# A change to a kernel

A Trainium2 kernel in raw Bass. Each change is traced through the code before it is run; then its result is given, and at the end why.

## The inputs

From the reference program:

~~~python
D_MODEL = 1024
BATCH = 1
SEQ = 512
DEPTH = 1
DEC_BATCH = 8
DEC_SEQ = 4
PAST_LEN = 4096
PAGE_SIZE = 128
MIX_WIDTH = 2 * D_MODEL
SSD_WIDTH = MIX_WIDTH // 2
SSD_HEAD_DIM = 64
SSD_HEADS = SSD_WIDTH // SSD_HEAD_DIM
SSD_GROUPS = 2
SSD_STATE = 64
SSD_CHUNK = 128
SSD_CONV_DIM = SSD_WIDTH + 2 * SSD_GROUPS * SSD_STATE
LRU_WIDTH = MIX_WIDTH - SSD_WIDTH
LRU_BLOCKS = 16
LRU_BLOCK_DIM = LRU_WIDTH // LRU_BLOCKS
LRU_C = 8.0
CONV_W = 4
IN_PROJ_DIM = SSD_WIDTH + SSD_CONV_DIM + SSD_HEADS + 2 * LRU_WIDTH
PEER_HEADS = 8
PEER_KEYS = 128
PEER_EXPERTS = PEER_KEYS * PEER_KEYS
PEER_TOPK = 16
PEER_QDIM = 256
PEER_HALF = PEER_QDIM // 2
PEER_BLOCK = 256
PLE_DIM = 256
EPS = 1e-6
kernel_name = 'hymba_ssd_rglru_peer_step'
~~~

The reference program's inputs, by name, type and shape:

~~~text
x_prompt: float32 [1, 512, 1024]
x_sample: float32 [8, 4, 1024]
state_ssd: float32 [1, 8, 16, 64, 64]
state_ssd_conv: float32 [1, 8, 3, 1280]
state_lru: float32 [1, 8, 1024]
state_lru_conv: float32 [1, 8, 3, 1024]
p_prompt: float32 [1, 1, 512, 256]
p_sample: float32 [1, 8, 4, 256]
norm_mix: float32 [1, 1024]
w_in: float32 [1, 1024, 4368]
conv_ssd_w: float32 [1, 4, 1280]
conv_ssd_b: float32 [1, 1280]
dt_bias: float32 [1, 16]
a_log: float32 [1, 16]
d_skip: float32 [1, 16]
norm_ssd: float32 [1, 1024]
conv_lru_w: float32 [1, 4, 1024]
conv_lru_b: float32 [1, 1024]
w_rgate: float32 [1, 16, 64, 64]
b_rgate: float32 [1, 1024]
w_igate: float32 [1, 16, 64, 64]
b_igate: float32 [1, 1024]
lru_lambda: float32 [1, 1024]
norm_lru: float32 [1, 1024]
w_out: float32 [1, 2048, 1024]
norm_ffn: float32 [1, 1024]
peer_wq: float32 [1, 1024, 2048]
peer_keys: float32 [1, 8, 2, 128, 128]
peer_u: float32 [1, 16384, 1024]
peer_v: float32 [1, 16384, 1024]
norm_ple_gate: float32 [1, 1024]
w_ple_gate: float32 [1, 1024, 1024]
w_ple_proj: float32 [1, 256, 1024]
norm_ple_out: float32 [1, 1024]
norm_final: float32 [1024]
~~~

## The kernel

This version passes the check below. Parts that the changes do not touch are left out, as marked.

~~~python
import concourse.bass as bass
from concourse import mybir
from contextlib import ExitStack
F32 = mybir.dt.float32
F32R = mybir.dt.float32r
BF16 = mybir.dt.bfloat16
U32 = mybir.dt.uint32
ALU = mybir.AluOpType
ACT = mybir.ActivationFunctionType
AX = mybir.AxisListType
ds = bass.ds
P = 128
D = 1024
ND = D // P
NP = 512
NB, LB = 8, 4
T = NP + NB * LB
HT = T // 2
CW = 4
NH, HD, NS, NG = 16, 64, 64, 2
HG = NH // NG
NC = NP // P
NXS = (D + 2 * NG * NS) // P
NXC = NXS + ND
PADP = CW - 1 + NP
PADT = PADP + NB * (CW - 1 + LB)
NCV = PADT - (CW - 1)
EPS = 1e-6
PH, PK, TK = 8, 128, 16
NDB = NC
DT = NP - P
NIT = 2 * PH + PK
HEAD_AT = [0, 6, 12, 18, 34, 40, 46, 52]
LOOK = [29, 63]
QITEM = [n + 2 * s for n in HEAD_AT for s in range(2)]
UITEM = [m for m in range(NIT) if m not in QITEM]
GTK = 32
NGB = DT // GTK
NU = DT // 4
NCD = 80
GCOL = NDB * 64 + TK
IDC = 160
XL0, GA0, ZZ0, XB0, OL0, OS0 = 1, 9, 17, 25, 35, 43
NW = OS0 + ND
# ... lines 45 to 50 stand in the diff
for _name, _n in [("norm_mix", ND), ("conv_w", CW * NXC), ("conv_b", NXC), ("norm_ssd", ND), ("b_r", ND),
                  ("b_i", ND), ("lam", ND), ("norm_lru", ND), ("norm_ffn", ND), ("norm_plg", ND),
                  ("norm_plo", ND), ("norm_fin", ND), ("d_skip", ND)]:
    COLS[_name] = _at
    _at += _n
NCOL = _at
def halves(ap):
    return ap.rearrange("p (h n) -> p h n", h=2)
def plan(nc, start, *specs):
    r = []
    for name, shape, dt in specs:
        n = 2 if dt == BF16 else 4
        for s in shape[1:]:
            n *= s
        assert start + n <= nc.sbuf_usable_end, (name, start, n)
        r.append(nc.alloc_sbuf_tensor_at(name, shape, dt, offset=start))
        start += (n + 31) // 32 * 32
    return r, start
class Shared:
    def __init__(self, nc, ctx):
        self.nc, self.ctx, self.named = nc, ctx, {}
        base = (nc.sbuf_base + 63) // 64 * 64
        (self.h, self.ident, self.ones, self.par, self.epsc), self.free = plan(
            nc, base, ("h", [P, ND, T], F32), ("ident", [P, P], F32), ("ones", [P, P], F32),
            ("par", [P, NCOL], F32), ("epsc", [P, 1], F32))
        self.free = (self.free + 63) // 64 * 64
        self.PS = ctx.enter_context(nc.psum_tensor("PS", [P, 8, 512], F32))
    def sem(self, name):
        if name not in self.named:
            self.named[name] = self.ctx.enter_context(self.nc.semaphore(name))
        return self.named[name]
    def pair(self, s, m=P):
        return self.PS[0:m, 2 * s:2 * s + 2, 0:HT]
    def col(self, name, i, n=1):
        c = COLS[name]
        return self.par[:, c + i:c + i + n]
    def norm_act(self, a, r, src, sq, rstd, ready=None, more=0):
        S = self.sem
        for k in range(ND):
            if r * ND + k >= 2:
                a.wait_ge(S("sq_free"), r * ND + k - 1)
            if ready:
                a.wait_ge(S(ready), more + k + 1)
            a.activation(sq[:, k % 2, :], src[:, k, :], ACT.Square).then_inc(S("sq_ready"), 1)
        a.wait_ge(S("sq_free"), (r + 1) * ND)
        if r >= 1:
            a.wait_ge(S("normed"), r * ND)
        a.activation(halves(rstd[:, :]), self.pair(3), ACT.Sqrt, scale=1.0 / D, bias=self.epsc[:, 0:1]
                     ).then_inc(S("root"), 1)
    def norm_pe(self, pe, r, sq):
        S = self.sem
        for k in range(ND):
            pe.wait_ge(S("sq_ready"), r * ND + k + 1)
            for q in range(2):
                m = pe.matmul(self.pair(3)[:, q, :], self.ones[:, :], sq[:, k % 2, q * HT:(q + 1) * HT],
                              start=(k == 0), stop=(k == ND - 1))
            m.then_inc(S("sq_free"), 1)
    def norm_dve(self, v, r, src, dst, g, rstd):
        S = self.sem
        v.wait_ge(S("root"), r + 1)
        v.reciprocal(rstd[:, :], rstd[:, :]).then_inc(S("rst"), 1)
        v.wait_ge(S("rst"), r + 1)
        for k in range(ND):
            v.scalar_tensor_tensor(out=dst[:, k, :], in0=src[:, k, :], scalar=self.col(g, k), in1=rstd[:, :],
                                   op0=ALU.mult, op1=ALU.mult).then_inc(S("normed"), 1)
class Ring:
    def __init__(self, nc, sh, uw, vn, start):
        self.S, self.uw, self.vn = sh.sem, uw, vn
        (self.Rw, self.Rh, self.Rl), self.end = plan(
            nc, start, ("Rw", [P, 4, D], F32), ("Rh", [P, 4, D], F32R), ("Rl", [P, 4, D], F32R))
    def load(self, sp, m):
        q = m % 4
# ... lines 123 to 129 stand in the diff
        a.wait_ge(self.S("rw%d" % q), 16 * (m // 4 + 1))
        if m >= 4:
            a.wait_ge(self.S("wmm"), m - 3)
        a.copy(self.Rh[:, q, :], self.Rw[:, q, :]).then_inc(self.S("rhi"), 1)
    def lo(self, v, m):
        q = m % 4
        v.wait_ge(self.S("rhi"), m + 1)
        v.tensor_tensor(self.Rl[:, q, :], self.Rw[:, q, :], self.Rh[:, q, :].bitcast(F32), ALU.subtract
                        ).then_inc(self.S("rlo"), 1)
def mixer(nc, sh, ring, x, wm, par, head, w_rg, w_ig, conv_in, s0, lru0, ssd_p, ssd_s, conv_o, lru_o):
    S, PS, pair, col = sh.sem, sh.PS, sh.pair, sh.col
    h, ident, ones, epsc, par_sb = sh.h, sh.ident, sh.ones, sh.epsc, sh.par
    SL = ND * T * 4
    def at(name, offset, shape, dt=F32):
        return nc.alloc_sbuf_tensor_at(name, shape, dt, offset=offset)
    def after(offset, size):
        return offset + (size + 63) // 64 * 64
    (xl, gg, sq, cin, cout, mask, mask2, TM, nacm, lv, lo_), A2 = plan(
        nc, sh.free, ("xl", [P, ND, T], F32), ("gg", [P, ND, T], F32), ("sq", [P, 2, T], F32),
        ("cin", [P, NXC, NB, CW - 1], F32), ("cout", [P, NXC, 27], F32), ("mask", [P, P], F32),
        ("mask2", [2 * 32, 32], F32), ("TM", [P, 3, NC, NH], F32), ("nacm", [P, NC, NH], F32),
        ("lv", [P, 7, ND], F32), ("lo", [P, ND, 1 + NB], F32))
    assert A2 <= sh.free + RING_AT
    A2 = sh.free + RING_AT
    AT = A2 + 2 * SL
    A3 = AT + 2 * SL
    (Wr, Whi, Wlo), A4 = plan(nc, A3, ("Wr", [P, 2, ND, P], F32), ("Whi", [P, 2, ND, P], F32R),
                              ("Wlo", [P, 2, ND, P], F32R))
    A5 = A4 + SL
    A6 = A5 + NXS * T * 4
    A7 = after(A6, 4 * PADT * 4)
    (Btok, rstd, AZ, l0, lt, spl, hv, segm, smS, eS, selJ, gmask, dec), end = plan(
        nc, A7, ("Btok", [P, NC, P], F32), ("rstd", [P, T], F32), ("AZ", [NH, 3, 2, 32], F32),
        ("l0", [P, ND, NB], F32), ("lt", [P, 4, NB], F32), ("spl", [P, 2, ND], F32), ("hv", [NH, 4], F32),
        ("segm", [64, NB], F32), ("smS", [64, 3, HG], F32), ("eS", [64, HG], F32), ("selJ", [NH, HG], F32),
        ("gmask", [NH, NG], F32), ("dec", [P, NC, HG], F32))
    xn = at("xn", A2 + SL, [P, ND, T])
    xhi = at("xhi", A2, [P, ND, T], F32R)
    xlo = at("xlo", A2 + SL, [P, ND, T], F32R)
    ylh = at("ylh", sh.free, [P, ND, T], F32R)
    yll = at("yll", sh.free + SL, [P, ND, T], F32R)
    ig = at("ig", AT, [P, ND, T])
    av = at("av", AT + SL, [P, 4, T])
    th = at("th", AT + SL + SL // 2, [P, 4, T])
    rg = at("rg", A5, [P, ND, T])
    dtw = at("dtw", A5, [NH, 6, T])
    smask = at("smask", A5 + 6 * T * 4, [NH, T])
    wr = at("wr", A4, [P, ND, P])
    wi = at("wi", A4 + 4096, [P, ND, P])
    dts, acs, eacs, wts = [at(nm, A4 + 8192 + q * T * 4, [NH, T]) for q, nm in
                           enumerate(("dts", "acs", "eacs", "wts"))]
    sz = at("sz", A4, [P, ND, T])
    xs = at("xs", A5, [P, NXS, T])
    xpad = at("xpad", A6, [P, 2, PADT])
    ctmp = at("ctmp", A6 + (2 * PADT * 4 + 31) // 32 * 32, [P, 2, PADT])
    (XZ, CZ, BZ, Ls, xdS, yoS, t1, CBs, CBm), _ = plan(
        nc, AT, ("XZ", [P, ND, 64], F32), ("CZ", [P, NB * 64 + 64], F32), ("BZ", [P, 64], F32),
        ("Ls", [64, HG, 32], F32), ("xdS", [64, HG * HD], F32), ("yoS", [64, HG * HD], F32),
        ("t1", [P, ND, 32], F32), ("CBs", [64, 32], F32), ("CBm", [P, NC, NG, P], F32))
    LA = AT + 14976
# ... lines 190 to 208 left out
    acsd = nc.dram_tensor("acsd", [NC, NH, P], F32, kind="Internal").ap()
    eacd = nc.dram_tensor("eacd", [NC, NH, P], F32, kind="Internal").ap()
    acss = nc.dram_tensor("acss", [NH, 32], F32, kind="Internal").ap()
    eacss = nc.dram_tensor("eacss", [NH, 32], F32, kind="Internal").ap()
# ... lines 213 to 218 left out
    def sync(sp):
# ... lines 220 to 223 left out
        def spread(dst, src, parts, sem):
            sp.dma_start(dst, src.partition_broadcast(parts)).then_inc(S(sem), 16)
# ... lines 226 to 237 left out
        for n in range(2, NW):
# ... lines 239 to 245 left out
            if n == 12:
                sp.wait_ge(S("spa"), 9)
                for dst, dss, src in ((acsd, acss, acs), (eacd, eacss, eacs)):
                    sp.dma_start(dst.rearrange("c h l -> h c l"), src[:, 0:NP].rearrange("h (c l) -> h c l", c=NC)
                                 ).then_inc(S("acd"), 16)
                    sp.dma_start(dss, src[:, NP:T]).then_inc(S("acd"), 16)
# ... lines 252 to 361 left out
    def tensor(pe):
        def pair_free(n):
# ... lines 364 to 366 left out
            elif i is not None:
# ... lines 368 to 416 left out
        def token_scalars():
# ... lines 418 to 420 left out
            for q, src in enumerate((acs, dts, wts)):
                for c in range(NC):
                    pe.transpose(PS[:, 4, (q * NC + c) * NH:(q * NC + c + 1) * NH], src[:, chunk(c)],
# ... lines 424 to 427 left out
        def sums(r, k, src):
            pe.wait_ge(S("sq_ready"), r * ND + k + 1)
            for q in range(2):
                m = pe.matmul(pair(3)[:, q, :], ones[:, :], src[:, q * HT:(q + 1) * HT],
# ... lines 432 to 579 left out
    def scalar(a):
# ... lines 581 to 634 left out
        def square(r, k, dst, src):
            a.activation(dst, src, ACT.Square).then_inc(S("sq_ready"), 1)
# ... lines 637 to 657 left out
        for n in range(1, NW + 1):
            p = n - 1
            i = conv_of(p)
            if i is not None:
# ... lines 662 to 711 left out
            if n == 18:
                a.preload_act_table(ACT.Gelu_apprx_tanh)
                for q in range(2):
                    a.wait_ge(S("gze"), ND)
                    a.activation(gg[:, 4 * q:4 * q + 4, :], gg[:, 4 * q:4 * q + 4, :], ACT.Gelu_apprx_tanh
# ... lines 717 to 797 left out
    def vector(v):
# ... lines 799 to 869 left out
        def state_in(c):
            for b in range(2):
                v.wait_ge(S("tr"), 2 * c + b + 1)
                src = PS[:, 6 + b, :].rearrange("p (j d) -> p j d", j=HG)
                for dst, q in ((xdt, 1), (xw, 2)):
                    v.tensor_tensor(dst[:, b * 512:(b + 1) * 512].rearrange("p (j d) -> p j d", j=HG), src,
# ... lines 876 to 964 left out
        for n in range(1, NW + 1):
            p = n - 1
            i = conv_of(p)
            if i is not None:
# ... lines 969 to 973 left out
            if n == 40:
                v.wait_ge(S("tr"), 2 * NC + 1)
                src = PS[0:64, 7, :].rearrange("p (j d) -> p j d", j=HG)
                for dst, q in ((xdS, 1), (xwS, 2)):
                    v.tensor_tensor(dst[:, :].rearrange("p (j d) -> p j d", j=HG), src,
# ... lines 979 to 1038 left out
            if n == 8:
# ... lines 1040 to 1043 left out
                for q, src in enumerate((acs, dts, wts)):
                    for g in range(NG):
                        v.tensor_scalar(AZ[:, q, g, :], src[:, NP:T], gmask[:, g:g + 1], None, ALU.mult
# ... lines 1047 to 1135 left out
                v.wait_ge(S("sad"), 4)
                v.tensor_tensor(xs[:, 0:ND, NP:T], t1[:, :, :], sz[:, 0:ND, NP:T], ALU.mult).then_inc(S("sad"), 1)
                for part in range(2):
                    for k in range(ND):
                        ssd_lo(k, part)
            if n == 43:
                v.wait_ge(S("ymm"), NC + 1)
                v.wait_ge(S("abs"), 64)
                v.tensor_tensor(s0s[:, :, :, :], s0s[:, :, :, :],
                                ces[:, :, LB - 1:32:LB].unsqueeze(3).broadcast_to([P, HG, NB, HD]), ALU.mult
                                ).then_inc(S("s0d"), 1)
                v.wait_ge(S("s0d"), 1)
            if n == OS0 + 1:
                recip(2, rstdB[:, :])
                v.sem_inc(S("normed"), ND)
            if OS0 < n <= OS0 + 4:
                sample_add(2 * (n - OS0 - 1))
                sample_add(2 * (n - OS0 - 1) + 1)
            if n >= OS0 + 1:
                if n >= OS0 + 3:
                    square_add(n - OS0 - 2)
                ssd_add(n - OS0 - 1)
            if n == NW - 1:
                for m in range(3):
                    ring.lo(v, m)
        ring.lo(v, 3)
    return sync, pool, tensor, scalar, vector
def experts(nc, sh, ring, keys, vn, un, early):
    S, PS, pair, h, ident = sh.sem, sh.PS, sh.pair, sh.h, sh.ident
    def after_mixer(e):
        for name, n in (("mm", NW), ("ose", 2 * ND), ("out_s", 16 * 3), ("sp_out", 16), ("root", 4)):
            e.wait_ge(S(name), n)
    (gd, dots, coef, idxU, xtok, Xh, Xl), R0 = plan(
        nc, sh.free, ("gd", [P, IDC], F32), ("dots", [P, IDC], F32), ("coef", [P, IDC], F32), ("idxU", [P, IDC], U32),
        ("xtok", [P, D], F32), ("Xh", [P, ND, T], F32R), ("Xl", [P, ND, T], F32R))
    assert R0 <= sh.free + RING_AT
    Rh, Rl = ring.Rh, ring.Rl
    (Ab, ug, yacc, yaccS, xtokS, fold), R0 = plan(
        nc, ring.end, ("Ab", [P, 4, DT], F32), ("ug", [P, 4, D], F32), ("yacc", [P, D], F32), ("yaccS", [P, D], F32),
        ("xtokS", [P, D], F32), ("fold", [P, 32], F32))
    sh.yaccS, sh.fold = yaccS, fold
    (rstd, qT, kT, tk, tkS, tr, cand, crep, m16, i16, b16, p16), R1 = plan(
        nc, R0, ("rstd_f", [P, T], F32),
        ("qT", [P, 2, T], F32), ("kT", [P, 2 * PH, PK], F32), ("tk", [P, 2, NDB, 2, PK], F32),
        ("tkS", [P, 2, 2, PK], F32), ("tr", [P, NDB + 1, 2, PK], F32), ("cand", [P, NDB + 1, NCD], F32),
        ("crep", [P, NDB + 1, NCD], F32), ("m16", [P, NDB + 1, 2, TK], F32), ("i16", [P, NDB + 1, 2, TK], U32),
        ("b16", [P, NDB + 1, TK], F32), ("p16", [P, NDB + 1, TK], U32))
    (xf,), R2 = plan(nc, R1, ("xf", [P, ND, T], F32))
    (pos, best, itop, itopS, E, tu_u, tu, ab, ij0, gm), e_ = plan(
        nc, R1, ("pos", [P, GCOL], U32), ("best", [P, GCOL], F32), ("itop", [P, NDB, 2, TK, 4], BF16),
        ("itopS", [P, 2, TK], BF16), ("E", [P, 2, TK, 64], BF16), ("tu_u", [P, 2, GCOL], U32),
        ("tu", [P, 5, GCOL], F32), ("ab", [P, 2, GCOL], BF16), ("ij0", [P, 2, 80], F32), ("gm", [P, 2, 17], F32))
    (gs, ijg, iota, iotaX), _ = plan(
        nc, max(R2, e_), ("gs", [P, NDB - 1, 3, P], F32), ("ijg", [P, 3, DT], F32), ("iota", [P, PK], F32),
        ("iotaX", [P, TK, 64], BF16))
    (Aoh, Boh, stg, Asq, ijn), g_ = plan(
        nc, R0, ("Aoh", [P, 4, 4, PK], F32), ("Boh", [P, 2, 8, PK], F32), ("stg", [P, 2, PK, GTK], F32), ("Asq", [P, 2, PK], F32), ("ijn", [P, DT], F32))
    assert g_ <= max(R2, e_)
    (Aq, Gq0, Hh, Hl), _ = plan(
        nc, R0, ("Aq", [P, 3, 4, DT], F32), ("Gq0", [P, NGB, 8 * GTK], F32),
# ... lines 1196 to 1207 stand in the diff
    def u_of(m):
        return UITEM.index(m) if m in UITEM else None
    def head_at(n, at):
        return HEAD_AT.index(n - at) if n - at in HEAD_AT else None
    def units_upto(n):
        return min(NU, max(0, (NU * (n - G0 + 1) + GEND - G0) // (GEND - G0 + 1)))
    def units(n):
        return range(units_upto(n - 1), units_upto(n))
    ROWS = [(46, 0), (78, 36), (VI - 1, 146), (NALL - 5, 2 * IDC)]
    def rows_upto(n):
        for (n0, r0), (n1, r1) in zip(ROWS, ROWS[1:]):
            if n <= n1:
                return r0 + max(0, n - n0) * (r1 - r0) // (n1 - n0)
        return 2 * IDC
    def rows(n):
        return range(rows_upto(n - 1), rows_upto(n))
    def sync(sp):
        after_mixer(sp)
# ... lines 1226 to 1248 stand in the diff
                    store_gates(j // 8)
            if m == NIT + 70:
                early[0](sp)
            if m == NIT + 6:
                sp.wait_ge(S("wmm"), NIT)
                load_g(1)
            if m < NALL:
                ring.load(sp, m)
            if n == GEND:
# ... lines 1258 to 1265 stand in the diff
                if i % 2 == 0:
                    load_g(i // 2)
                load_a(i)
    def pool(p):
        after_mixer(p)
        p.iota(iotaX[:, :, :], [[1, TK], [0, 64]], base=0, channel_multiplier=0, allow_small_or_imprecise_dtypes=True
               ).then_inc(S("cst"), 1)
        p.iota(iota[:, :], [[1, PK]], base=0, channel_multiplier=0, allow_small_or_imprecise_dtypes=True
               ).then_inc(S("cst"), 1)
        p.memset(yacc[:, :], 0.0).then_inc(S("cst"), 1)
        p.memset(yaccS[:, :], 0.0).then_inc(S("cst"), 1)
        p.wait_ge(S("cst"), 4)
        for r in range(2 * IDC):
            if r % 80 == 0 and r < IDC:
                p.wait_ge(S("idx"), r // 80 + 1)
            need(p, "sdt", r - 3)
            p.indirect_dma_start(out=ug[:, r % 4, :], out_offset=None, in_=un if r < IDC else vn,
                                 in_offset=bass.IndirectOffsetOnAxis(ap=idxU[:, r % IDC:r % IDC + 1], axis=0)
                                 ).then_inc(S("gt%d" % (r % 4)), 16)
    def tensor(pe):
        pe.wait_ge(S("s0d"), 1 + NB)
        pe.wait_ge(S("keys_in"), 16)
        def first_items():
            pe.wait_ge(S("rlo"), 2)
            for k in range(ND):
                pe.wait_ge(S("xl"), k + 1)
                w = slice(k * P, (k + 1) * P)
                for w_sb, x_sb, first, last in ((Rh, Xh, k == 0, False), (Rh, Xl, False, False),
                                                (Rl, Xh, False, k == ND - 1)):
                    for f in range(2):
                        r = pe.matmul(pair(1)[:, f, :], w_sb[:, 0, w], x_sb[:, k, f * HT:(f + 1) * HT],
                                      start=first, stop=last)
                if k == ND - 1:
                    r.then_inc(S("wmm"), 1)
                for w_sb, x_sb, first, last in ((Rh, Xh, k == 0, False), (Rh, Xl, False, False),
                                                (Rl, Xh, False, k == ND - 1)):
                    r = pe.matmul(PS[:, 0, 0:DT], w_sb[:, 1, w], x_sb[:, k, P:NP], start=first, stop=last)
            r.then_inc(S("wmm"), 1)
        def q_item(m, i):
            q = m % 4
            pe.wait_ge(S("rlo"), m + 1)
            need(pe, "qev", i)
            for k in range(ND):
                w = slice(k * P, (k + 1) * P)
                for w_sb, x_sb, first, last in ((Rh, Xh, k == 0, False), (Rh, Xl, False, False),
                                                (Rl, Xh, False, k == ND - 1)):
                    for f in range(2):
                        r = pe.matmul(pair(1)[:, f, :], w_sb[:, q, w], x_sb[:, k, f * HT:(f + 1) * HT],
                                      start=first, stop=last)
            r.then_inc(S("wmm"), 1)
        def u_item(m, g):
            q = m % 4
            pe.wait_ge(S("rlo"), m + 1)
            need(pe, "glu", g - 1)
            out = PS[:, g % 2, 0:DT]
            for k in range(ND):
                w = slice(k * P, (k + 1) * P)
                pe.matmul(out, Rh[:, q, w], Xh[:, k, P:NP], start=(k == 0), stop=False)
                pe.matmul(out, Rh[:, q, w], Xl[:, k, P:NP], start=False, stop=False)
                r = pe.matmul(out, Rl[:, q, w], Xh[:, k, P:NP], start=False, stop=(k == ND - 1))
            r.then_inc(S("wmm"), 1)
        def v_item(m):
# ... lines 1328 to 1331 left out
            for d in range(ND):
# ... lines 1333 to 1336 left out
                r = pe.matmul(out, Rl[:, q, w], hh, start=False, stop=(g == PK - 1))
                if g == PK - 1:
# ... lines 1339 to 1344 left out
                m = pe.transpose(PS[:, 4 + k // 4, (k % 4) * P:(k % 4 + 1) * P], xf[:, k, 0:P], ident[:, :])
            m.then_inc(S("xt"), 1)
            for k in range(ND):
                m = pe.transpose(PS[:, 6 + k // 4, (k % 4) * P:(k % 4 + 1) * P], ug[:, 0, k * P:(k + 1) * P],
                                 ident[:, :])
            m.then_inc(S("xt"), 1)
        def scores(hd):
            pe.wait_ge(S("qev"), 2 * hd + 2)
            if hd == 0:
                pe.wait_ge(S("xtc"), 4)
            need(pe, "tkc", 4 * hd)
            q = hd % 4
            for s in range(2):
                for b in range(NDB):
                    m = pe.matmul(PS[:, 4 + 2 * s, b * PK:(b + 1) * PK],
                                  qT[:, s, b * P:(b + 1) * P], kT[:, 2 * hd + s, :], start=True, stop=True)
                m = pe.matmul(PS[32 * q:32 * q + 32, 5 + 2 * s, 0:PK], qT[:, s, NP:T], kT[:, 2 * hd + s, :],
                              start=True, stop=True)
                m.then_inc(S("scm"), 1)
        def turns():
            pe.wait_ge(S("sx"), 2)
            for b in range(NDB - 1):
                for q in range(3):
                    m = pe.transpose(PS[:, 4 + b, q * P:(q + 1) * P], gs[:, b, q, :], ident[:, :])
                m.then_inc(S("gtp"), 1)
        def gate_unit(j):
            pe.wait_ge(S("ga"), j + 1)
            pe.wait_ge(S("gaa"), 2 * j + 2)
            pe.wait_ge(S("gb"), j // 2 + 1)
            need(pe, "gev", j - 1)
            for u in range(4):
                t = 4 * (j % 2) + u
                out = PS[:, 2 + j % 2, u * PK:(u + 1) * PK]
                m = pe.matmul(out, Boh[:, (j // 2) % 2, t, :], Aoh[:, j % 4, u, :], start=True, stop=True)
            m.then_inc(S("gmm"), 1)
        first_items()
        token_rows()
        for n in range(2, NIT):
            if u_of(n) is None:
                q_item(n, QITEM.index(n))
            else:
                u_item(n, u_of(n))
            if head_at(n, 3) is not None:
                scores(head_at(n, 3))
            if n == TURN:
                turns()
            for j in units(n):
                gate_unit(j)
        pe.wait_ge(S("glu"), PK)
        pe.wait_ge(S("gev"), NU)
        for n in range(NIT, NALL):
            if n == NALL - 1:
                pe.wait_ge(S("sdt"), 2 * IDC)
            v_item(n)
    def scalar(a):
        a.wait_ge(S("sq_free"), 4 * ND)
        a.activation(halves(rstd[:, :]), pair(3), ACT.Sqrt, scale=1.0 / D, bias=sh.epsc[:, 0:1]).then_inc(S("root"), 1)
        a.preload_act_table(ACT.Gelu_apprx_tanh)
        def q_out(n, i):
            a.wait_ge(S("wmm"), n + 1)
            need(a, "scm", i - 1)
# ... lines 1406 to 1413 stand in the diff
                a.wait_ge(S("scm"), 2 * hd + s + 1)
                need(a, "tkd", hd - 1)
                a.copy(tk[:, hd % 2, :, s, :], PS[:, 4 + 2 * s, :].rearrange("p (b k) -> p b k", b=NDB)
                       ).then_inc(S("tkc"), 1)
                a.copy(tkS[r, q, s, :], PS[r, 5 + 2 * s, 0:PK]).then_inc(S("tkc"), 1)
        def turn_out(b):
            a.wait_ge(S("gtp"), b + 1)
            a.copy(ijg[:, :, b * P:(b + 1) * P], PS[:, 4 + b, 0:3 * P].rearrange("p (q t) -> p q t", q=3)
                   ).then_inc(S("gtc"), 1)
            a.mul(ijn[:, b * P:(b + 1) * P], PS[:, 4 + b, 2 * P:3 * P], -2.0).then_inc(S("gtn"), 1)
        def one_hot_act(j):
            t = 4 * j + 3
            a.wait_ge(S("gtc"), t // P + 1)
            a.wait_ge(S("gtn"), t // P + 1)
            need(a, "gmm", j - 3)
            a.activation(Asq[:, j % 2, :], iota[:, :], ACT.Square, scale=-1.0, bias=ijg[:, 0, t:t + 1]
                         ).then_inc(S("gaa"), 1)
            a.wait_ge(S("gaa"), 2 * j + 1)
            a.activation(Aoh[:, j % 4, 3, :], Asq[:, j % 2, :], ACT.Relu, scale=ijn[:, t:t + 1],
                         bias=ijg[:, 2, t:t + 1]).then_inc(S("gaa"), 1)
        def gate_out(j):
            b = j // 8
            a.wait_ge(S("gmm"), j + 1)
            if j % 8 == 0 and b >= 2:
                a.wait_ge(S("gw%d" % (b % 2)), 16 * (b // 2))
            a.copy(stg[:, b % 2, :, 4 * (j % 8):4 * (j % 8) + 4].rearrange("p i t -> p t i"),
                   PS[:, 2 + j % 2, :].rearrange("p (t i) -> p t i", t=4)).then_inc(S("gev"), 1)
        def h_hi(i):
            a.wait_ge(S("hfd"), i + 1)
            need(a, "wmm", VI + 4 * (i - 1) if i >= 2 else 0)
            a.copy(Hh[:, i % 2, :, :], Aq[:, i % 3, :, :]).then_inc(S("hhi"), 1)
        def exps(g):
            a.preload_act_table(ACT.Exp)
            a.wait_ge(S("smx"), g + 1)
            a.activation(tu[:, 4, :], tu[:, 4, :], ACT.Exp).then_inc(S("cf"), 1)
            a.preload_act_table(ACT.Gelu_apprx_tanh)
        for k in range(ND):
            a.wait_ge(S("normed"), 3 * ND + k + 1)
            a.copy(Xh[:, k, :], xf[:, k, :]).then_inc(S("xs"), 1)
        a.wait_ge(S("out_s"), 16 * 3)
        for n in range(NIT):
            if u_of(n) is None:
                q_out(n, QITEM.index(n))
            else:
                u_out(n, u_of(n))
            ring.hi(a, n + 4)
            if n == 1:
                for s, dst in enumerate((xtok, xtokS)):
                    a.wait_ge(S("xt"), s + 1)
                    for q in range(2):
                        a.copy(dst[:, q * 512:(q + 1) * 512], PS[:, 4 + 2 * s + q, :]).then_inc(S("xtc"), 1)
            if head_at(n, 4) is not None:
                score_out(head_at(n, 4))
            if n in (LOOK[0] + 1, LOOK[1] + 1):
                exps(LOOK.index(n - 1))
            if n == TURN + 1:
                for b in range(NDB - 1):
                    turn_out(b)
            for j in units(n + 1):
                one_hot_act(j)
            for j in units(n):
                gate_out(j)
            if n == NIT - 1:
                h_hi(0)
        for n in range(NIT, NALL):
            if n + 4 < NALL:
                ring.hi(a, n + 4)
            if n == NIT + 100:
                early[1](a)
            g = n - VI
            if g % 4 == 1 and g // 4 + 1 < PK // 4:
                h_hi(g // 4 + 1)
            if rows_upto(n) >= IDC > rows_upto(n - 1):
                a.wait_ge(S("sdt"), IDC)
                a.activation(coef[:, :], dots[:, :], ACT.Gelu_apprx_tanh).then_inc(S("cf"), 1)
    def vector(v):
# ... lines 1490 to 1507 left out
        def topk(hd, part):
# ... lines 1509 to 1511 left out
            def src(b, c):
                return tk[:, hp, b, c, :] if b < NDB else tkS[:, g, c, :]
            if part == 0:
                v.wait_ge(S("tkc"), 4 * hd + 4)
                for b, c in sets:
                    v.max(m16[:, b, c, 0:8], src(b, c)).then_inc(tc, one())
                v.wait_ge(tc, ntc[0])
                for b, c in sets:
                    v.max_index(i16[:, b, c, 0:8], m16[:, b, c, 0:8], src(b, c)).then_inc(tc, one())
            elif part == 1:
                for b, c in sets:
                    v.match_replace(tr[:, b, c, :], m16[:, b, c, 0:8], src(b, c), LOW).then_inc(tc, one())
# ... lines 1524 to 1585 left out
            v.tensor_tensor(tu[:, 1, :], u, tu[:, 2, :], ALU.subtract).then_inc(tc, one())
            v.tensor_scalar(tu[:, 0, :], t, 1.0, 8.0, ALU.is_equal, ALU.mult).then_inc(tc, one())
            v.wait_ge(tc, ntc[0])
            v.tensor_tensor(ab[:, 1, :], tu[:, 0, :], tu[:, 1, :], ALU.add).then_inc(tc, one())
            v.wait_ge(tc, ntc[0])
        def tree(e, out):
            for m in (8, 4, 2):
                v.tensor_tensor(e[:, :, 0:m, :], e[:, :, 0:m, :], e[:, :, m:2 * m, :], ALU.add).then_inc(tc, one())
                v.wait_ge(tc, ntc[0])
            v.tensor_tensor(out, e[:, :, 0, :], e[:, :, 1, :], ALU.add).then_inc(tc, one())
        def lookup(g, b):
            v.wait_ge(tc, ntc[0])
            if b < NDB:
                v.tensor_tensor(E[:, :, :, :], ab[:, :, 64 * b:64 * b + 64].unsqueeze(2).broadcast_to([P, 2, TK, 64]),
                                    iotaX[:, :, :].unsqueeze(1).broadcast_to([P, 2, TK, 64]), ALU.is_equal).then_inc(tc, one())
                v.wait_ge(tc, ntc[0])
                e4 = E[:, :, :, :].rearrange("p q x (k h) -> p (q x) k h", h=4)
                v.tensor_tensor(e4, e4, itop[:, b, :, :, :].rearrange("p q x h -> p (q x) h").unsqueeze(2)
                                    .broadcast_to([P, 2 * TK, TK, 4]), ALU.mult).then_inc(tc, one())
                v.wait_ge(tc, ntc[0])
                tree(E, ij0[:, :, 0:64] if b == 0 else gs[:, b - 1, 0:2, 64 * g:64 * g + 64])
            else:
                e = E[:, :, :, 0:TK]
                v.tensor_tensor(e, ab[:, :, NDB * 64:].unsqueeze(2).broadcast_to([P, 2, TK, TK]),
                                    iotaX[:, :, 0:TK].unsqueeze(1).broadcast_to([P, 2, TK, TK]), ALU.is_equal).then_inc(tc, one())
                v.wait_ge(tc, ntc[0])
                v.tensor_tensor(e, e, itopS[:, :, :].unsqueeze(3).broadcast_to([P, 2, TK, TK]), ALU.mult).then_inc(tc, one())
                v.wait_ge(tc, ntc[0])
                tree(e, ij0[:, :, 64:80])
                v.wait_ge(tc, ntc[0])
                v.scalar_tensor_tensor(out=idxU[:, 80 * g:80 * g + 80], in0=ij0[:, 0, :], scalar=float(PK),
                                           in1=ij0[:, 1, :], op0=ALU.mult, op1=ALU.add).then_inc(tc, one())
        def softmax(g):
            v.wait_ge(S("cf"), g + 1)
            sm = tu[:, 4, :]
            v.tensor_reduce(gm[:, 0, 0:16].rearrange("p (b h) -> p b h", b=NDB),
                                std(sm).rearrange("p b k h -> p b h k"), AX.X, ALU.add).then_inc(tc, one())
            v.tensor_reduce(gm[:, 0, 16:17], sm[:, NDB * 64:], AX.X, ALU.add).then_inc(tc, one())
            v.wait_ge(tc, ntc[0])
            v.reciprocal(gm[:, 1, :], gm[:, 0, :]).then_inc(tc, one())
            v.wait_ge(tc, ntc[0])
            rc = gm[:, 1, 0:16].rearrange("p (b h) -> p b h", b=NDB).unsqueeze(2).broadcast_to([P, NDB, TK, 4])
            v.tensor_tensor(gs[:, :, 2, 64 * g:64 * g + 64].rearrange("p b (k h) -> p b k h", h=4),
                                std(sm)[:, 1:, :, :], rc[:, 1:, :, :], ALU.mult).then_inc(tc, one())
            v.tensor_tensor(gd[:, 80 * g:80 * g + 64].rearrange("p (k h) -> p k h", h=4),
                                sm[:, 0:64].rearrange("p (k h) -> p k h", h=4),
                                gm[:, 1, 0:4].unsqueeze(1).broadcast_to([P, TK, 4]), ALU.mult).then_inc(tc, one())
            v.tensor_scalar(gd[:, 80 * g + 64:80 * g + 80], sm[:, NDB * 64:], gm[:, 1, 16:17], None, ALU.mult).then_inc(tc, one())
            v.wait_ge(tc, ntc[0])
            v.sem_inc(S("idx"), 1)
            v.sem_inc(S("sx"), 1)
        def one_hot_a(j):
            need(v, "gmm", j - 3)
            for u in range(3):
                t = 4 * j + u
                m = v.tensor_scalar(Aoh[:, j % 4, u, :], iota[:, :], ijg[:, 0, t:t + 1],
                                    ijg[:, 2, t:t + 1], ALU.is_equal, ALU.mult)
            m.then_inc(S("ga"), 1)
        def one_hot_b(j):
            need(v, "gmm", 2 * j - 2)
            v.tensor_tensor(Boh[:, j % 2, :, :], iota[:, :].unsqueeze(1).broadcast_to([P, 8, PK]),
# ... lines 1647 to 1653 stand in the diff
                            Gq[(i // 2) % 2][:, :, (i % 2) * 4 * GTK:(i % 2 + 1) * 4 * GTK]
                            .rearrange("p b (i t) -> p i b t", i=4), ALU.mult).then_inc(S("hfd"), 1)
        def h_lo(i):
            v.wait_ge(S("hhi"), i + 1)
            v.tensor_tensor(Hl[:, i % 2, :, :], Aq[:, i % 3, :, :], Hh[:, i % 2, :, :].bitcast(F32), ALU.subtract
                            ).then_inc(S("hlo"), 1)
        def row(r):
            q, c = r % 4, r % IDC
            own = c % 80 < 64
            v.wait_ge(S("gt%d" % q), 16 * (r // 4 + 1))
            if r < IDC:
                v.tensor_tensor_reduce(ug[:, q, :], ug[:, q, :], (xtok if own else xtokS)[:, :], 1.0, 0.0, ALU.mult,
                                       ALU.add, dots[:, c:c + 1]).then_inc(S("sdt"), 1)
            else:
                y = yacc if own else yaccS
                v.wait_ge(S("sdt"), r)
                v.scalar_tensor_tensor(out=y[:, :], in0=ug[:, q, :], scalar=coef[:, c:c + 1],
                                       in1=y[:, :], op0=ALU.mult, op1=ALU.add).then_inc(S("sdt"), 1)
        v.wait_ge(S("cst"), 4)
        for n in range(NALL):
            if n + 4 < NALL:
                ring.lo(v, n + 4)
            for part in range(6):
                if head_at(n, 5 + part) is not None:
                    topk(head_at(n, 5 + part), part)
            for g in range(2):
                step = n - LOOK[g]
                if step == 0:
                    decode(g)
                if 1 <= step < 9 and step % 2 == 1:
                    lookup(g, step // 2)
                if step == 8:
                    lookup(g, NDB)
                if step == 9:
                    softmax(g)
            if n == 0:
                v.wait_ge(S("out_s"), 16 * 3)
                v.wait_ge(S("normed"), 4 * ND)
                v.tensor_copy(ug[:, 0, :].rearrange("p (k q t) -> p k q t", k=ND, q=4),
                              xf[:, :, NP:T].unsqueeze(2).broadcast_to([P, ND, 4, 32])).then_inc(S("x4"), 1)
            if n == 3:
                v.tensor_reduce(fold[:, :], ident[:, :].rearrange("p (q t) -> p t q", q=4), AX.X, ALU.add
                                ).then_inc(S("x4"), 1)
            if n == 4:
                v.wait_ge(S("xtc"), 4)
            for j in units(n + 2):
                if j % 32 == 0:
                    v.wait_ge(S("gtc"), j // 32 + 1)
                if j % 2 == 0:
                    one_hot_b(j // 2)
                one_hot_a(j)
            g = n - VI
            if n == NIT + 101:
                early[2](v)
            if n == NIT - 2:
                h_full(0)
            if n == NIT - 1:
                h_lo(0)
            if g >= 0 and g % 4 == 0 and g // 4 + 1 < PK // 4:
                h_full(g // 4 + 1)
            if g >= 0 and g % 4 == 2 and g // 4 + 1 < PK // 4:
# ... lines 1715 to 1728 left out
def closing(nc, sh, pT, w_plg, w_plp, y):
    S, PS, pair, h, ones = sh.sem, sh.PS, sh.pair, sh.h, sh.ones
    NALL = NIT + PK
# ... lines 1732 to 1740 left out
    B0 = A0 + 3 * 16 * D + 4 * 4 * DT
    C0 = B0 + 16 * D
    D0 = C0 + 3 * 4 * D + 128
    E0 = D0 + 4 * 3 * 4 * DT + 4 * NGB * 8 * GTK + 2 * 4 * 8 * DT
# ... lines 1745 to 1765 left out
    def early_sync(sp):
        sp.wait_ge(S("wmm"), NIT)
        sp.wait_ge(S("sdt"), IDC)
        sp.wait_ge(S("gmm"), NU)
# ... lines 1770 to 1772 left out
    def early_scalar(a):
        a.wait_ge(S("wmm"), NIT)
        a.wait_ge(S("gmm"), NU)
# ... lines 1776 to 1803 left out
    def tensor(pe):
# ... lines 1805 to 1832 left out
        def total(q, src, first, last):
            return pe.matmul(PS[:, 6 + q, 0:HT], ones[:, :], src, start=first, stop=last)
# ... lines 1835 to 1865 left out
    def scalar(a):
# ... lines 1867 to 1883 left out
        def root(buf, src, count):
            a.wait_ge(S("cpe"), count)
            a.activation(buf, src, ACT.Sqrt, scale=1.0 / D, bias=sh.epsc[:, 0:1]).then_inc(S("root"), 1)
# ... lines 1887 to 2002 left out
def build(nc, x, wm, par, head, w_rg, w_ig, conv_in, s0, lru0, keys, uw, vn, un, pT, w_plg, w_plp, y, ssd_p, ssd_s, conv_o, lru_o):
    with ExitStack() as ctx:
        sh = Shared(nc, ctx)
        ring = Ring(nc, sh, uw, vn, sh.free + RING_AT)
        early, last = closing(nc, sh, pT, w_plg, w_plp, y)
        stages = (mixer(nc, sh, ring, x, wm, par, head, w_rg, w_ig, conv_in, s0, lru0, ssd_p, ssd_s, conv_o, lru_o),
                  experts(nc, sh, ring, keys, vn, un, early), last)
# ... lines 2010 to 2030 left out
def layout(i):
# ... lines 2032 to 2064 left out
    d["keys"] = np.ascontiguousarray(g["peer_keys"][0].reshape(2 * PH, PK, P).transpose(2, 0, 1))
    u = g["peer_u"][0]
    uw = np.empty((NIT, P, ND, P), np.float32)
    uw[QITEM] = tiles(g["peer_wq"][0])
    uw[UITEM] = u.reshape(PK, PK, ND, P).transpose(0, 3, 2, 1)
    d["uw"] = uw
    d["un"], d["vn"] = u, g["peer_v"][0]
# ... lines 2072 to 2077 left out
def kernel(**inputs):
# ... lines 2079 to 2083 left out
    args = {n: nc.dram_tensor(n, a.shape, mybir.dt.from_np(a.dtype), kind="ExternalInput").ap() for n, a in d.items()}
    args |= {n: nc.dram_tensor(n, s, F32, kind="ExternalOutput").ap() for n, s in OUTS.items()}
# ... lines 2086 to 2098 left out
~~~

## The check

Each version is built for the chip and then run in the instruction-level simulator with its race detector on. The run must end, and the outputs must be finite and agree with the reference within bounds. A version can fail by a data race, a semaphore race, a deadlock, NaN or inf, wrong values, a read of memory that it has not written, or a refusal by the build. The simulator fills memory that was never written with NaN and refuses most reads of bytes that still belong to an earlier tile. The race detector takes semaphore waits and drains, with what follows from them, as order. Queue order serves between TensorE's matmuls and transposes, except in the row-tile case below; on another engine it does not order a compute instruction's write after an earlier compute instruction's read, whatever the distance. It also counts as data races, when nothing orders them, two engines on one PSUM bank and 32-partition quadrant, reads included; two matmuls from different row tiles of one tiling mode into one bank and quadrant; and two Pool instructions in which different Q7 cores both read or both write the same 16 partitions, the cores being counted from each operand's start partition. A wait on an engine's compute instruction covers its earlier compute instructions. Most reads of SBUF or PSUM bytes last written under another tensor's name are refused, padding included.

## Change 1, to the kernel above

~~~diff
--- before.py
+++ after.py
@@ -45,6 +45,7 @@
 XBT = [8, 9] + list(range(ND))
 RING_AT = 4 * 512 + 2 * 4 * D + 2 * 4 * ND * T
 KP = 256 // P
+UKEEP = PK - 8
 NEG = -1e30
 COLS = {}
 _at = 0
@@ -123,7 +124,8 @@
         if m >= 4:
             sp.wait_ge(self.S("rhi"), m - 3)
             sp.wait_ge(self.S("rlo"), m - 3)
-        src = self.uw[m, :, :, :].rearrange("p k j -> p (k j)") if m < NIT else self.vn[(m - NIT) * P:(m - NIT + 1) * P, :]
+        b = (m - NIT + UKEEP) % PK * P
+        src = self.uw[m, :, :, :].rearrange("p k j -> p (k j)") if m < NIT else self.vn[b:b + P, :]
         sp.dma_start(self.Rw[:, q, :], src).then_inc(self.S("rw%d" % q), 16)
     def hi(self, a, m):
         q = m % 4
@@ -1196,12 +1198,14 @@
         ("Hh", [P, 2, 4, DT], F32R), ("Hl", [P, 2, 4, DT], F32R))
     Gq = [Gq0, nc.alloc_sbuf_tensor_at("Gq1", [P, NGB, 8 * GTK], F32, offset=sh.free + 4 * 640 + 4 * D + 4 * ND * T)]
     gates = nc.dram_tensor("gates", [NGB, P, PK, GTK], F32, kind="Internal").ap()
-    acts = nc.dram_tensor("acts", [PK, P, DT], F32, kind="Internal").ap()
+    acts = nc.dram_tensor("acts", [PK // 4, P, 4, DT], F32, kind="Internal").ap()
     VI = NIT
     NALL = NIT + PK
     TURN = 77
     G0 = 79
     GEND = 139
+    def v_block(g):
+        return (g + UKEEP) % PK
     def need(e, name, v):
         if v > 0:
             e.wait_ge(S(name), v)
@@ -1226,23 +1230,24 @@
         sp.dma_start(kT[:, :, :], keys).then_inc(S("keys_in"), 16)
         def store_act(u):
             sp.wait_ge(S("glu"), u + 1)
-            sp.dma_start(acts[u, :, :], Ab[:, u % 4, :]).then_inc(S("as%d" % (u % 4)), 16)
+            sp.dma_start(acts[u // 4, :, u % 4, :], Ab[:, u % 4, :]).then_inc(S("as%d" % (u % 4)), 16)
         def store_gates(b):
             sp.wait_ge(S("gev"), 8 * (b + 1))
             sp.dma_start(gates[b, :, :, :], stg[:, b % 2, :, :]).then_inc(S("gw%d" % (b % 2)), 16)
         def load_a(i):
+            b = v_block(4 * i) // 4
             need(sp, "hlo", i - 2)
             for s in range(4):
-                sp.wait_ge(S("as%d" % s), 16 * (i + 1))
-            sp.dma_start(Aq[:, i % 3, :, :], acts[4 * i:4 * i + 4, :, :].rearrange("i p t -> p i t")
-                         ).then_inc(S("aq%d" % (i % 3)), 16)
+                sp.wait_ge(S("as%d" % s), 16 * (b + 1))
+            sp.dma_start(Aq[:, i % 3, :, :], acts[b, :, :, :]).then_inc(S("aq%d" % (i % 3)), 16)
         def load_g(o):
             need(sp, "hfd", 2 * o - 2)
-            sp.dma_start(Gq[o % 2][:, :, :], gates[:, :, 8 * o:8 * o + 8, :].rearrange("b p i t -> p b (i t)")
+            b = v_block(8 * o)
+            sp.dma_start(Gq[o % 2][:, :, :], gates[:, :, b:b + 8, :].rearrange("b p i t -> p b (i t)")
                          ).then_inc(S("gq%d" % (o % 2)), 16)
         for m in range(4, NALL + 8):
             n = m - 8
-            if n >= 0 and u_of(n) is not None:
+            if n >= 0 and u_of(n) is not None and u_of(n) < UKEEP:
                 store_act(u_of(n))
             for j in units(n):
                 if j % 8 == 7:
@@ -1258,8 +1263,7 @@
                 sp.wait_ge(S("gw0"), 16 * ((NGB + 1) // 2))
                 sp.wait_ge(S("gw1"), 16 * (NGB // 2))
                 load_g(0)
-                for i in range(3):
-                    load_a(i)
+                load_a(2)
             g = m - 7 - VI
             if g >= -2 and g % 4 == 2 and g // 4 + 4 < PK // 4:
                 i = g // 4 + 4
@@ -1406,8 +1410,12 @@
             a.copy(halves(qT[:, i % 2, :]), pair(1)).then_inc(S("qev"), 1)
         def u_out(n, g):
             a.wait_ge(S("wmm"), n + 1)
-            need(a, "as%d" % (g % 4), 16 * (g // 4))
-            a.activation(Ab[:, g % 4, :], PS[:, g % 2, 0:DT], ACT.Gelu_apprx_tanh).then_inc(S("glu"), 1)
+            if g == UKEEP:
+                a.wait_ge(S("gmm"), NU)
+            if g < UKEEP:
+                need(a, "as%d" % (g % 4), 16 * (g // 4))
+            out = Ab[:, g % 4, :] if g < UKEEP else Aq[:, (g - UKEEP) // 4, g % 4, :]
+            a.activation(out, PS[:, g % 2, 0:DT], ACT.Gelu_apprx_tanh).then_inc(S("glu"), 1)
         def score_out(hd):
             q, r = hd // 4, slice(32 * (hd % 4), 32 * (hd % 4) + 32)
             for s in range(2):
@@ -1647,7 +1655,10 @@
                             ijg[:, 1, 8 * j:8 * j + 8].unsqueeze(2).broadcast_to([P, 8, PK]),
                             ALU.is_equal).then_inc(S("gb"), 1)
         def h_full(i):
-            v.wait_ge(S("aq%d" % (i % 3)), 16 * (i // 3 + 1))
+            if i < 2:
+                v.wait_ge(S("glu"), UKEEP + 4 * i + 4)
+            else:
+                v.wait_ge(S("aq%d" % (i % 3)), 16 * (i // 3 + (1 if i % 3 == 2 else 0)))
             v.wait_ge(S("gq%d" % ((i // 2) % 2)), 16 * (i // 4 + 1))
             v.tensor_tensor(Aq[:, i % 3, :, :].rearrange("p i (b t) -> p i b t", b=NGB),
                             Aq[:, i % 3, :, :].rearrange("p i (b t) -> p i b t", b=NGB),
~~~

### Trace

1. The diff, hunk by hunk:
 - `UKEEP = PK - 8`, a new constant.
 - `Ring.load`: rows of `vn` for m >= NIT are rotated; touches `Rw` slot m % 4.
 - `acts` becomes [PK//4, P, 4, DT]; `v_block(g)` is added.
 - `store_act` writes `acts[u // 4, :, u % 4, :]`, semaphores `as0`..`as3`.
 - `load_a(i)` reads `acts[b]` with b = v_block(4i)//4 and waits 16*(b+1); `load_g(o)` reads gates from v_block(8o).
 - `store_act` runs only for u < UKEEP; at GEND only `load_a(2)` remains of the three.
 - `u_out`: a wait on `gmm` >= NU at g == UKEEP; outputs from UKEEP on go to `Aq` slots 0 and 1.
 - `h_full`: i < 2 waits on `glu`; later ones get a new `aq` count.

2. Constants. PK = 128, so UKEEP = 120. NIT = 2*8 + 128 = 144 and NALL = 272. DT = 384, NU = 96, NGB = 12. QITEM is 0, 2, 6, 8, 12, 14, 18, 20, 34, 36, 40, 42, 46, 48, 52, 54: sixteen items, all below 55. Hence u = m - 16 after that, UITEM[120] = 136 and UITEM[127] = 143.

3. Does the rotation agree everywhere? For ring item m = 144, b = 120*128; m = 151 gives 127*128; m = 152 gives 0; m = 271 gives 119*128. `v_block(g)` gives 120, 127, 0, 119 for g = 0, 7, 8, 127. `load_g(0)` takes gate rows 120..127, `load_g(1)` rows 0..7 and `load_g(15)` rows 112..119. `load_a(2)` has v_block(8) = 0, so b = 0; `load_a(31)` has v_block(124) = 116, so b = 29. All three sources match, and no slice crosses 128.

4. Do the `as` counts suffice? Stored u are 0..119, thirty per slot, so each `as` ends at 480. `load_a(31)` waits 16*30 = 480, exactly met. `load_a(2)` waits 16. `u_out` at g = 119 waits 16*29 on `as3`, met by the store of u = 115. These counts close.

5. Do the `aq` counts in `h_full` fit? `load_a` now runs for i = 2 at GEND, then i = 3 (g = -2), 4 and so on. Slot 2: i = 2 waits 16*(0+1) = 16, i = 5 waits 32. Slot 0: i = 3 waits 16*1, its first load; i = 6 waits 32. Slot 1: i = 4 waits 16. i = 31 (slot 1) waits 160, loads 4, 7, ..., 31 being ten. Each matches. `load_a(3)` has `hlo` >= 1 before overwriting slot 0, which orders the last read of H group 0.

6. What bytes do the direct writes hit? `Aq` and the tuple `Aoh`, `Boh`, `stg`, `Asq`, `ijn` both start at R0. One Aq slot is 4*384*4 = 6144 bytes; slots 0 and 1 cover 0..12288. `Aoh` covers 0..8192 and `Boh` 8192..16384. So each direct write, from `u_out(136, 120)` on, must follow the last matmul reading the bytes of `Aoh` or `Boh` that it overlays. The new line intends that: `if g == UKEEP: a.wait_ge(S("gmm"), NU)`, that is `gmm` >= 96 at scalar iteration n = 136.

7. Can `gmm` reach 96 while ScalarE stands at the start of n = 136? The printed increment is one per `gate_unit(j)`, at its last matmul. `gate_unit(j)` first waits `pe.wait_ge(S("gaa"), 2 * j + 2)`, and the printed increments of `gaa` are the two in `one_hot_act(j)`, on ScalarE. ScalarE issues `one_hot_act(j)` for j in `units(n + 1)`, after the `u_out` of that n.

8. Counts by `units_upto(n)` = (96*(n-78) + 60)//61. For n = 79: 156//61 = 2. For n = 109: 3036//61 = 49. For n = 136: 5628//61 = 92. For n = 137: 5724//61 = 93. For n = 138: 5820//61 = 95. For n = 139: 5916//61 = 96. ScalarE's iteration n = 135 covers `units(136)`, so the last issued before iteration 136 is `one_hot_act(91)`, leaving `gaa` at 184. `gate_unit(92)` needs 186. Its producer `one_hot_act(92)` is in `units(137)`, at the end of ScalarE's iteration 136, behind the wait.

9. Could another path lift `gmm`? TensorE reaches `gate_unit(92)` in iteration 137 and stops at `gaa` >= 186. At that point `gmm` is at most 92. ScalarE waits for 96. The wait precedes the activation and the one-hots in the same instruction stream, and an engine's stream does not pass its own wait. The cycle is ScalarE wait `gmm` >= 96, then `gate_unit(95)`, then `gaa` >= 192, then `one_hot_act(95)` in ScalarE iteration 138.

10. A second edge confirms it: even with the one-hots ready, `gate_unit(95)` sits in TensorE iteration 139, after `u_item(138, 122)`, which needs `glu` >= 121. That count requires `u_out` of g = 120, which is behind the same wait. The earlier program had its `Aq` loads on SP at n = GEND, where the stall held no gate producer on ScalarE.

11. Is anything met before this point? Up to n = 135 the changed code only alters where `acts` is stored, from the same `Ab` slots, and the AP `acts[u // 4, :, u % 4, :]` is 128 partitions by 384 elements, matching `Ab[:, u % 4, :]`. Ring loads for rotated rows begin at m = 144, and wait on `rhi` and `rlo`. The operands are legal: ScalarE writes fp32 SBUF from PSUM.

12. Weighing: the index rotation, store counts and load counts are consistent, and the overlay of `Aq` on `Aoh`/`Boh` would be protected by the very wait that was added. That wait is placed three iterations too early for its count: 92 units are the most that can be done, 96 are asked. The stall does not depend on timing, so the forecast is that the run stops with ScalarE, TensorE and then all others waiting.

Verdict before the run: it deadlocks (chance of passing: 3 in 100).

### Result

The version deadlocked.

~~~text
DeadlockException: Deadlock detected!
simulate(): machine quiescent with 18 timeline(s) still parked — deadlock:
  core 0 I-1073: parked on SemWait { wait: SyncWait { sync_type: semaphore, id: 133, ant_name: Some("rhi"), wait_mode: sem_ge_imm, wait_value: Some(141), wait_reg: None }, receive_overhead_ns: 0 }
  core 0 I-10981: parked on SemWait { wait: SyncWait { sync_type: semaphore, id: 211, ant_name: Some("gaa"), wait_mode: sem_ge_imm, wait_value: Some(186), wait_reg: None }, receive_overhead_ns: 12 }
  core 0 I-17499: parked on SemWait { wait: SyncWait { sync_type: semaphore, id: 152, ant_name: Some("gmm"), wait_mode: sem_ge_imm, wait_value: Some(96), wait_reg: None }, receive_overhead_ns: 8 }
  core 0 I-20909: parked on SemWait { wait: SyncWait { sync_type: semaphore, id: 133, ant_name: Some("rhi"), wait_mode: sem_ge_imm, wait_value: Some(141), wait_reg: None }, receive_overhead_ns: 7 }
[cut]
~~~

## Trying a fix

Steps 7 to 10 found this fault: the parked `gmm` >= 96 is ScalarE's wait at `g == UKEEP`, and `gaa` >= 186 is TensorE's in `gate_unit(92)`. The 96 units must be able to finish while ScalarE stands at its wait in iteration 136; ending them at 135 keeps the protective wait and the direct writes.

~~~diff
--- before.py
+++ after.py
@@ -1204,5 +1204,5 @@
     TURN = 77
     G0 = 79
-    GEND = 139
+    GEND = 135
     def v_block(g):
         return (g + UKEEP) % PK
~~~

`units_upto(135)` becomes (96*57 + 56)//57 = 96. `one_hot_act(95)` falls in ScalarE iteration 134 and `gate_unit(95)` in TensorE iteration 135, both before the `gmm` wait. No iteration takes more than two units, so the buffer distances stay as before. SP still waits for all `gw` stores before loading. Left-out lines that assume the old end, or a race in the direct `Aq` writes that the deadlock hid, remain the risk. Chance of passing: 85 in 100.

The patched version passed the check.

The pass confirms that the wait in `u_out` can be met once `GEND = 135` puts `one_hot_act(95)` in ScalarE's iteration 134. That cures the fault, with the protective wait and the direct `Aq` writes kept; the patched version was not run on a chip. It gives up four iterations over which the gate units were spread. By the same counts `GEND = 136` would also do, untested.

## Why change 1 failed

The deciding rule comes from the code: a stream cannot wait for a count whose producers need later instructions of that same stream.

Before the change ScalarE had no such wait. `u_out` wrote only `Ab`, and SP began to fill `Aq` at `GEND`. The `gev` waits in `store_gates`, then those on `gw0` and `gw1`, put the loads after the last use of `Aoh`, `Boh` and `stg`, and SP produces nothing that a gate unit needs at that point.

A chip would hang as well, because the same semaphore values are unreachable on any timing; not run.

The trace in hindsight. The forecast was right. Steps 7 to 9 decided it: they predicted the very `gaa` and `gmm` waits printed. Step 10's second edge also recounts. The index rotation, store counts and `aq` counts of steps 3 to 5 recount correctly. The failing run stopped before the V phase, so it tested neither the rotation, the `as` waits of `load_a` nor the `aq` counts. The patched version ran through that phase and passed with all of them in place, along with the protection of `Aoh` and `Boh` from step 6, though no run tested any of these alone. Steps 7 and 9 counted only the printed increments of `gaa` and `gmm`; the parked waits agree with that count.

To carry over. When a wait for the final count of another engine is added inside a software-pipelined loop, compute how far that count can get from what the waiting engine has already issued at that iteration, including the producers placed later in the same loop body.
